# A change to a kernel

A Trainium2 kernel in Tile for eight cores. Each change is traced through the code before it is run; then its result is given, and at the end why.

## The inputs

From the reference program:

~~~python
D_MODEL = 1024
BATCH = 1
SEQ = 2048
DEPTH = 1
HEAD_DIM = 64
N_HEADS_A = 8
N_KV_A = 2
N_HEADS_B = 8
D_A = N_HEADS_A * HEAD_DIM
D_KV_A = N_KV_A * HEAD_DIM
D_B = N_HEADS_B * HEAD_DIM
D_MIX = D_A + D_B
D_IN = D_A + 2 * D_KV_A + 3 * D_B
D_FF = 4 * D_MODEL
D_PLE = 256
GRID_W = 64
ROPE_THETA = 10000.0
ROPE_HALF = HEAD_DIM // 2
Q_BLOCK = 128
DILATED_PATTERNS = ((128, 1), (512, 4), (2048, 16))
N_BUCKETS = 32
MAX_DISTANCE = 1024
EPS = 1e-6
NEG_BIG = -1e30
kernel_name = "hymba_axial_gqa_dilated_swa_encoder_layer"
_drawn_inputs = setup_float32
def setup_float32(seed: int = 0) -> dict:
    key = jax.random.key(0)
    ks = jax.random.split(key, 20)
    nrm = lambda k, shape, scale: jax.random.normal(k, shape, jnp.float32) * scale
    gain = lambda k, shape: 1.0 + 0.05 * jax.random.normal(k, shape, jnp.float32)
    return {
        "x": nrm(ks[0], (BATCH, SEQ, D_MODEL), 1.0),
        "p": nrm(ks[1], (DEPTH, BATCH, SEQ, D_PLE), 1.0),
        "w_in": nrm(ks[2], (DEPTH, D_MODEL, D_IN), D_MODEL ** -0.5),
        "g_attn_pre": gain(ks[3], (DEPTH, D_MODEL)),
        "g_q": gain(ks[4], (DEPTH, HEAD_DIM)),
        "g_k": gain(ks[5], (DEPTH, HEAD_DIM)),
        "g_out_a": gain(ks[6], (DEPTH, D_A)),
        "g_out_b": gain(ks[7], (DEPTH, D_B)),
        "w_out": nrm(ks[8], (DEPTH, D_MIX, D_MODEL), D_MIX ** -0.5),
        "g_attn_post": gain(ks[9], (DEPTH, D_MODEL)),
        "rel_bias": nrm(ks[10], (N_BUCKETS, N_HEADS_B), 0.5),
        "g_mlp_pre": gain(ks[11], (DEPTH, D_MODEL)),
        "w_ff1": nrm(ks[12], (DEPTH, D_MODEL, D_FF), D_MODEL ** -0.5),
        "w_ff2": nrm(ks[13], (DEPTH, D_FF, D_MODEL), D_FF ** -0.5),
        "g_mlp_post": gain(ks[14], (DEPTH, D_MODEL)),
        "g_ple": gain(ks[15], (DEPTH, D_MODEL)),
        "w_ple_gate": nrm(ks[16], (DEPTH, D_MODEL, D_MODEL), D_MODEL ** -0.5),
        "w_ple_proj": nrm(ks[17], (DEPTH, D_PLE, D_MODEL), D_PLE ** -0.5),
    }
def setup_float32(seed=0):
    import zlib
    import numpy as np
    out = dict(_drawn_inputs(seed))
    spreads = {}
    factors = {'g_ple': 23.875}
    for name, (base, spread) in spreads.items():
        noise = np.random.default_rng([zlib.crc32(name.encode()), seed]).standard_normal(out[name].shape)
        drawn = base * np.exp(spread * noise) if base else spread * noise
        out[name] = __import__('jax').numpy.asarray(drawn.astype(out[name].dtype))
    for name, factor in factors.items():
        out[name] = (out[name] * factor).astype(out[name].dtype)
    return out
def setup_inputs():
    return {k: jnp.asarray(v).astype(jnp.bfloat16) for k, v in setup_float32(0).items()}
~~~

## The kernel

This version passes the check below. Parts that the changes do not touch are left out, as marked.

~~~python
import contextlib
import math
import ml_dtypes
import numpy as np
import concourse.bass as bass
from concourse import mybir
BF = mybir.dt.bfloat16
F32 = mybir.dt.float32
ACT = mybir.ActivationFunctionType
ALU = mybir.AluOpType
AX = mybir.AxisListType
GROUPS = [list(range(8))]
EPS = 1e-6
# ... lines 14 to 40 left out
    return sel
def _rope():
    t = np.arange(2048)
    inv = (10000.0 ** (-np.arange(16, dtype=np.float32) / 16)).astype(np.float32)
# ... lines 45 to 51 stand in the diff
    x = ins["x"]
    dve, act, gps, pe, sp = nc.vector, nc.scalar, nc.gpsimd, nc.tensor, nc.sync
    c_ident = nc.inline_tensor(np.eye(128).astype(ml_dtypes.bfloat16), name="c_ident")
    c_sel = nc.inline_tensor(_bias_select().astype(ml_dtypes.bfloat16), name="c_sel")
    c_rope = nc.inline_tensor(_rope(), name="c_rope")
# ... lines 57 to 63 stand in the diff
        small = es.enter_context(tc.tile_pool(name="small", bufs=4))
        ffw = es.enter_context(tc.tile_pool(name="ffw", bufs=1))
        def bank(tag, shape, dtype=F32):
            return ps.tile(shape, dtype, tag=tag, name=tag, bufs=1)
        def unit(shape, dtype=F32):
            return ps.tile(shape, dtype, tag="u", name="u", bufs=2)
# ... lines 70 to 72 left out
        att = es_att.enter_context(tc.tile_pool(name="att", bufs=1, side="right"))
        es_proj = contextlib.ExitStack()
        early = es_proj.enter_context(tc.tile_pool(name="early", bufs=1))
        work = es_proj.enter_context(tc.tile_pool(name="work", bufs=2))
        w_in = ins["w_in"][0].rearrange("(k p) c -> p k c", p=128)
        xo = const.tile([128, 2, 1024], BF, name="xo")
# ... lines 79 to 81 left out
        sp.dma_start(out=w_kv[:], in_=w_in[:, :, 512:768])
        gcol = const.tile([128, 3, 8], BF, name="gcol")
        act.dma_start(out=gcol[:, 2], in_=ins["g_attn_pre"][0].rearrange("(k p) -> p k", p=128))
        ident = const.tile([128, 128], BF, name="ident")
        act.dma_start(out=ident[:], in_=c_ident[:, :])
        pid = sp.partition_id()
        kvh = pid // 4
        gqk = early.tile([128, 2, 64], BF, name="gqk")
# ... lines 90 to 99 stand in the diff
            o = bank("b", [128, 512])
            for _ in range(n):
                pe.matmul(o[:, 0:cols], lhsT=idle[:, 0:128], rhs=idle[:, 0:cols], start=True, stop=True)
        warm(10, 512)
        eps1 = const.tile([128, 2], F32, name="eps1")
        dve.memset(eps1[:, 0:1], EPS)
        dve.memset(eps1[:, 1:2], 64 * EPS)
        mhalf = const.tile([128, 1], F32, name="mhalf")
        dve.memset(mhalf[:], -0.5)
# ... lines 109 to 116 stand in the diff
                eng.tensor_mul(
                    out=t1[:, :, 32 * h : 32 * h + 32], in0=src[:, :, 0:32],
                    in1=g[:, :, 32 * h : 32 * h + 32].to_broadcast([128, n, 32]),
                )
            eng.tensor_mul(
                out=t2[:, :, 0:32], in0=src[:, :, 32:64], in1=gneg[:, which : which + 1, :].to_broadcast([128, n, 32])
            )
            eng.tensor_mul(out=t2[:, :, 32:64], in0=src[:, :, 32:64], in1=g[:, :, 0:32].to_broadcast([128, n, 32]))
        def norm_rope(v, t1, t2, shape, tag):
            sq = work.tile([128, *shape, 64], BF, name="sq" + tag)
            dve.tensor_mul(out=sq[:], in0=v, in1=v)
            s2 = small.tile([128, *shape], F32, name="s2" + tag)
            dve.tensor_reduce(out=s2[:], in_=sq[:], axis=AX.X, op=ALU.add)
            sf = s2[:].rearrange("p a b -> p (a b)") if len(shape) == 2 else s2[:]
            rsqrt(sf, sf, eps1[:, 1:2])
            a = work.tile([128, *shape, 64], BF, name="ra" + tag)
            b = work.tile([128, *shape, 64], BF, name="rb" + tag)
            e = (slice(None),) * (1 + len(shape))
            lo, hi = (*e, slice(0, 32)), (*e, slice(32, 64))
            dve.tensor_mul(out=a[:], in0=v, in1=t1)
            dve.tensor_mul(out=b[lo], in0=v[hi], in1=t2[lo])
# ... lines 138 to 147 stand in the diff
        kv_all = early.tile([128, 8, 520], BF, name="kv_all")
        dve.memset(kv_own[:, 256:520].rearrange("p (h t c) -> p t h c", h=2, t=2)[:, :, :, 64:66], 1.0)
        kv = bank("a", [128, 2, 256])
        cc = es_proj.enter_context(
            tc.collective(
                replica_groups=GROUPS, shared_outs=[*(e[:] for t in xT_all for e in t), kv_all[:]], sems=5
            )
        )
        def gather_x(t, e):
            dst = xT_all[t][e][:].rearrange("p r k c -> p r (k c)")
            sem = cc.sems[2 * t + e]
            inc = cc.remote_dma_broadcast_einops(
                dst, xT_own[t][e][:].rearrange("p k c -> p (k c)"), remote_sem=sem, repeat="R p f -> S p R f"
            )
            cc.wait_inc(sem, inc, acquire=[dst])
        xn, tps = [], []
        for t in T2:
            xn.append(work.tile([128, 1024], BF, name="xn"))
            ss = small.tile([128, 1], F32, name="ss")
# ... lines 167 to 172 stand in the diff
                pe.transpose(tps[t][k // 4][:, k % 4, :], xn[t][:, k * 128 : k * 128 + 128], ident[:])
            dve.tensor_tensor(
                out=xT_own[t][0][:], in0=tps[t][0][:], in1=gpre[:, 0:4].unsqueeze(2).to_broadcast([128, 4, 128]),
# ... lines 176 to 184 left out
        for t in T2:
            for k in range(8):
                pe.matmul(
                    kv[:, t, :], lhsT=xT_own[t][k // 4][:, k % 4, :], rhs=w_kv[:, k, :], start=k == 0, stop=k == 7
# ... lines 189 to 201 stand in the diff
        )
        act.copy(
            out=kv_own[:, 256:520].rearrange("p (h t c) -> p t h c", h=2, t=2)[:, :, :, 0:64],
# ... lines 205 to 211 left out
        for hh in T2:
            pe.transpose(tkk[:, hh, :], kvs[:, hh].rearrange("p t c -> p (t c)"), ident[:])
        dve.tensor_copy(out=kv_own[:, 0:256].rearrange("p (t c) -> p t c", t=2), in_=tkk[:])
        inc = cc.remote_dma_broadcast_einops(kv_all[:], kv_own[:], remote_sem=cc.sems[4], repeat="R p f -> S p R f")
# ... lines 216 to 232 stand in the diff
        for hh in T2:
            mp = bank("cd"[hh], [128, 512])
            pe.matmul(
                mp[:], lhsT=eb[:].to_broadcast([32, 128]), rhs=sel[:, hh * 512 : hh * 512 + 512],
                start=True, stop=True,
            )
# ... lines 239 to 252 stand in the diff
        md = mdram[:]
        sp.dma_start(out=m1[:], in_=bass.AP(md.tensor, md.offset + 127, [[1023, 128], [0, 4], [1, 256]]))
        sp.dma_start(out=m2[:], in_=bass.AP(md.tensor, md.offset + 384 + 127, [[1023, 128], [0, 4], [1, 256]]))
        sp.dma_start(out=m3[:], in_=bass.AP(md.tensor, md.offset + 768 + 127, [[1023, 128], [1, 128]]))
        w_out = w16("w_out")
        wo = ins["w_out"][0]
        sp.dma_start(out=w_out[0:64], in_=wo[0:512, :].rearrange("(h p) d -> p h d", p=64))
        sp.dma_start(out=w_out[64:128], in_=wo[512:1024, :].rearrange("(h p) d -> p h d", p=64))
        f1 = ins["w_ff1"][0].rearrange("(k p) f -> p k f", p=128)
        w_ff1 = []
        def load_ff1(c):
            w_ff1.append(w16("w_ff1"))
            for e in T2:
# ... lines 266 to 340 stand in the diff
        v2 = attb.tile([128, 4, 4, 66], BF, name="v2")
        v3 = attb.tile([128, 16, 66], BF, name="v3")
        vv = vdram[:].rearrange("(j p r) c -> r p j c", p=128, r=4)
        for rr in range(4):
            sp.dma_start(out=v2[:, rr], in_=vv[rr])
        sp.dma_start(out=v3[:], in_=vdram[:].rearrange("(p r) c -> p r c", r=16))
        go = const.tile([128, 8], BF, name="go")
        sp.dma_start(out=go[0:64], in_=ins["g_out_a"][0].rearrange("(h p) -> p h", p=64))
        sp.dma_start(out=go[64:128], in_=ins["g_out_b"][0].rearrange("(h p) -> p h", p=64))
        sp.dma_start(out=gcol[:, 0], in_=ins["g_mlp_pre"][0].rearrange("(k p) -> p k", p=128))
        sp.dma_start(out=gcol[:, 1], in_=ins["g_ple"][0].rearrange("(k p) -> p k", p=128))
# ... lines 352 to 362 stand in the diff
                b = t0 // 512
                m = min(n - c0, -(-((b + 1) * 512 - t0) // step))
                o = t0 - 512 * b
                pe.matmul(
                    ob[b][:, o : o + (m - 1) * step + 1 : step], lhsT=v, rhs=pt[:, c0 : c0 + m],
                    start=not started[b], stop=False, skip_group_check=True,
# ... lines 369 to 418 stand in the diff
                pe.transpose(tb[:, i // 2, i % 2, 0:65], obs[:, c0 : c0 + 128], ident[0:65, 0:65])
            rd = small.tile([128, 4, 2], F32, name="rd")
            dve.reciprocal(out=rd[:], in_=tb[:, :, :, 64])
# ... lines 422 to 426 left out
        late = es.enter_context(tc.tile_pool(name="late", bufs=1, reuse_waits="tile"))
        work = es.enter_context(tc.tile_pool(name="work2", bufs=2, reuse_waits="tile"))
        def mean_sq(src, n, dst, on_dve=False):
            junk = work.tile([128, 1024], BF, name="junk", bufs=1)
            j = junk[:, 0 : int(np.prod(src.shape[1:]))]
            if len(src.shape) == 3:
                j = j.rearrange("p (a b) -> p a b", a=src.shape[1])
            if on_dve:
                dve.scalar_tensor_tensor(j, src, 1 / n, src, ALU.mult, ALU.mult, accum_out=dst)
            else:
                act.activation(out=j, in_=src, func=ACT.Square, scale=n**-0.5, accum_out=dst)
        def transposed(src, tag):
            tp = bank(tag, [128, 8, 128], BF)
            for k in range(8):
                pe.transpose(tp[:, k, :], src[:, 128 * k : 128 * k + 128], ident[:])
            return tp
        def times_rows(dst, src, g):
            dve.tensor_tensor(out=dst, in0=src, in1=g.unsqueeze(2).to_broadcast([128, 8, 128]), op=ALU.mult)
        def mm512(o, lhsT, w, n, c):
            for k in range(n):
# ... lines 447 to 460 stand in the diff
            else:
                dve.scalar_tensor_tensor(v[:, 0:1], v[:, 0:1], bias, v[:, 1:2], ALU.add, ALU.add)
# ... lines 463 to 469 stand in the diff
        x3 = [late.tile([128, 8, 128], BF, name=f"x3{t}") for t in T2]
        fT = [late.tile([128, 32, 128], BF, name=f"fT{t}") for t in T2]
# ... lines 472 to 502 stand in the diff
                    for k in range(8):
                        pe.matmul(
                            pf[:, e, :], lhsT=w_ff1[f // 8][:, k, c0 : c0 + 128], rhs=x2[t][:, k, :],
# ... lines 506 to 516 stand in the diff
            for t in T2:
                for k in T2:
                    pe.transpose(tpp[:, t, k, :], po[:, t, 128 * k : 128 * k + 128], ident[:])
            dve.tensor_copy(out=poT[:], in_=tpp[:])
            for t in T2:
                for c in T2:
# ... lines 523 to 550 stand in the diff
        sp.dma_start(out=arrived[:], in_=yr[1][0:1, 0, 0:2])
        late2 = es.enter_context(tc.tile_pool(name="late2", bufs=1, side="right", reuse_waits="tile"))
        f2 = ins["w_ff2"][0].rearrange("(k p) d -> p k d", p=128)
        w_ff2 = []
        for c in range(4):
            w_ff2.append(late2.tile([128, 8, 1024], BF, name=f"w_ff2{c}") if c < 2 else w16("w_ff2"))
            for e in T2:
                sp.dma_start(
                    out=w_ff2[c][:, 4 * e : 4 * e + 4, :], in_=f2[:, 8 * c + 4 * e : 8 * c + 4 * e + 4, :]
# ... lines 560 to 594 stand in the diff
                sem = cc.sems[c if t == 0 else 2 + c]
                inc = cc.remote_dma_broadcast_einops(
                    every[t][:, :, cs], fin[t][:, cs], remote_sem=sem, repeat="R p f -> S p R f"
                )
                cc.wait_inc(sem, inc, acquire=[every[t][:, :, cs]])
# ... lines 600 to 610 stand in the diff
~~~

## The check

Each version is built for the chip and then run in the instruction-level simulator with its race detector on. The run must end, and the outputs must be finite and agree with the reference within bounds. A version can fail by a data race, a semaphore race, a deadlock, NaN or inf, wrong values, a read of memory that it has not written, or a refusal by the build. The simulator fills memory that was never written with NaN and refuses most reads of bytes that still belong to an earlier tile. Tile gives a tile its slot at its first write; tiles of one tag take their slots in the order in which the code first writes them, while other ready work may be reordered; a deadlock over slots is found when the kernel is built. The race detector takes semaphore waits and drains, with what follows from them, as order. Queue order serves between TensorE's matmuls and transposes, except in the row-tile case below; on another engine it does not order a compute instruction's write after an earlier compute instruction's read, whatever the distance. It also counts as data races, when nothing orders them, two engines on one PSUM bank and 32-partition quadrant, reads included; two matmuls from different row tiles of one tiling mode into one bank and quadrant; and two Pool instructions in which different Q7 cores both read or both write the same 16 partitions, the cores being counted from each operand's start partition. A wait on an engine's compute instruction covers its earlier compute instructions. Most reads of SBUF or PSUM bytes last written under another tensor's name are refused, padding included.

## Change 1, to the kernel above

~~~diff
--- before.py
+++ after.py
@@ -45,7 +45,9 @@
     ang = np.concatenate(
         [(t // 64)[:, None] * inv, (t % 64)[:, None] * inv], axis=-1
     ).astype(np.float32)
-    return (8 * np.concatenate([np.cos(ang), np.sin(ang)], -1)).astype(ml_dtypes.bfloat16)
+    tab = 8 * np.concatenate([np.cos(ang), np.sin(ang)], -1)
+    tab = tab.reshape(16, 128, 64).transpose(1, 0, 2).reshape(128, 1024)
+    return np.ascontiguousarray(tab).astype(ml_dtypes.bfloat16)
 def kernel(tc, ins, outs):
     nc = tc.nc
     out = outs[0]
@@ -57,7 +59,7 @@
     act.preload_act_table_set("natural_log_exp_and_others")
     T2 = range(2)
     with contextlib.ExitStack() as es:
-        es.enter_context(tc.manual_schedule(engines={mybir.EngineType.SP}))
+        es.enter_context(tc.manual_schedule())
         const = es.enter_context(tc.tile_pool(name="const", bufs=1))
         ps = es.enter_context(tc.psum_pool(name="ps", bufs=1))
         dram = es.enter_context(tc.tile_pool(name="dram", bufs=1, space=bass.MemoryType.DRAM))
@@ -90,10 +92,13 @@
         act.dma_start(out=gqk[:, 0], in_=ins["g_q"][0].partition_broadcast(128))
         act.dma_start(out=gqk[:, 1], in_=ins["g_k"][0].partition_broadcast(128))
         rown = early.tile([128, 2, 64], BF, name="rown")
-        sp.dma_start(out=rown[:], in_=c_rope[bass.ds(pid * 256, 256), :].rearrange("(t p) c -> p t c", p=128))
+        sp.dma_start(out=rown[:].rearrange("p t c -> p (t c)"), in_=c_rope[:, bass.ds(pid * 128, 128)])
         w_sb = early.tile([128, 8, 256], BF, name="w_sb")
-        for j, col in enumerate([pid * 64, pid * 64 + 1792, pid * 64 + 768, pid * 64 + 1280]):
-            sp.dma_start(out=w_sb[:, :, j * 64 : j * 64 + 64], in_=w_in[:, :, bass.ds(col, 64)])
+        cols = [pid * 64, pid * 64 + 1792, pid * 64 + 768, pid * 64 + 1280]
+        for j in T2:
+            sp.dma_start(out=w_sb[:, :, j * 64 : j * 64 + 64], in_=w_in[:, :, bass.ds(cols[j], 64)])
+        rope = early.tile([128, 16, 64], BF, name="rope")
+        sp.dma_start(out=rope[:].rearrange("p t c -> p (t c)"), in_=c_rope[:, :])
         idle = early.tile([128, 512], BF, name="idle")
         dve.memset(idle[:], 0.0)
         def warm(n, cols):
@@ -109,8 +114,15 @@
         def rsqrt(dst, src, bias):
             act.activation(out=dst, in_=src, func=ACT.Ln, bias=bias)
             act.activation(out=dst, in_=dst, func=ACT.Exp, scale=-0.5)
-        gneg = early.tile([128, 2, 32], BF, name="gneg")
-        dve.tensor_scalar_mul(gneg[:], gqk[:, :, 32:64], -1.0)
+        ka = att.tile([128, 2048], BF, name="ka")
+        kbz = att.tile([128, 2048], BF, name="kbz")
+        qkb = att.tile([128, 2048], BF, name="qkb")
+        va = att.tile([128, 16, 66], BF, name="va")
+        vb = att.tile([128, 16, 66], BF, name="vb")
+        dve.memset(ka[64:128, :], 0.0)
+        dve.memset(vb[:, :, 64:66], 1.0)
+        gpre = const.tile([128, 8], F32, name="gpre")
+        dve.tensor_copy(out=gpre[:], in_=gcol[:, 2])
         def rope_tables(eng, t1, t2, src, which, n):
             g = gqk[:, which : which + 1, :]
             for h in T2:
@@ -138,10 +150,6 @@
             dve.tensor_mul(out=b[hi], in0=v[lo], in1=t2[hi])
             dve.tensor_add(out=a[:], in0=a[:], in1=b[:])
             dve.tensor_mul(out=v, in0=a[:], in1=s2[:].unsqueeze(len(shape) + 1).to_broadcast([128, *shape, 64]))
-        gpre = const.tile([128, 8], F32, name="gpre")
-        dve.tensor_copy(out=gpre[:], in_=gcol[:, 2])
-        tk = early.tile([128, 2, 2, 64], BF, name="tk")
-        rope_tables(dve, tk[:, 0], tk[:, 1], rown[:], 1, 2)
         xT_own = [[early.tile([128, 4, 128], BF, name=f"xT_own{t}{e}") for e in T2] for t in T2]
         xT_all = [[early.tile([128, 8, 4, 128], BF, name=f"xT_all{t}{e}") for e in T2] for t in T2]
         kv_own = early.tile([128, 520], BF, name="kv_own")
@@ -167,6 +175,12 @@
             act.activation(out=xn[t][:], in_=xo[:, t, :], func=ACT.Square, scale=1 / 32, accum_out=ss[:])
             rsqrt(ss[:], ss[:], eps1[:, 0:1])
             dve.tensor_scalar_mul(xn[t][:], xo[:, t, :], ss[:])
+        gneg = early.tile([128, 2, 32], BF, name="gneg")
+        dve.tensor_scalar_mul(gneg[:], gqk[:, :, 32:64], -1.0)
+        tk = early.tile([128, 2, 2, 64], BF, name="tk")
+        rope_tables(dve, tk[:, 0], tk[:, 1], rown[:], 1, 2)
+        t1q = early.tile([128, 16, 64], BF, name="t1q")
+        t2q = early.tile([128, 16, 64], BF, name="t2q")
         for t in T2:
             tps.append([unit([128, 4, 128], BF) if t else bank("cd"[e], [128, 4, 128], BF) for e in T2])
             for k in range(8):
@@ -189,13 +203,14 @@
                 )
         passed = dram.tile([1, 2], BF, name="passed")
         sp.dma_start(out=passed[:], in_=xT_own[1][1][0:1, 0, 0:2])
-        rope = early.tile([128, 16, 64], BF, name="rope")
-        sp.dma_start(out=rope[:], in_=c_rope[:, :].rearrange("(t p) c -> p t c", p=128))
+        for j in (2, 3):
+            sp.dma_start(out=w_sb[:, :, j * 64 : j * 64 + 64], in_=w_in[:, :, bass.ds(cols[j], 64)])
         rb = early.tile([32, 1], BF, name="rb")
         sp.dma_start(out=rb[:], in_=ins["rel_bias"][:, bass.ds(pid, 1)])
         sel = early.tile([32, 1024], BF, name="sel")
         sp.dma_start(out=sel[:], in_=c_sel[:, :])
         warm(8, 512)
+        rope_tables(dve, t1q[:], t2q[:], rope[:], 0, 16)
         kvs = work.tile([128, 2, 2, 64], BF, name="kvs", bufs=1)
         dve.tensor_copy(
             out=kvs[:].rearrange("p h t c -> p t h c"), in_=kv[:, :, 0:128].rearrange("p t (h c) -> p t h c", h=2)
@@ -216,17 +231,110 @@
         cc.wait_inc(cc.sems[4], inc, acquire=[kv_all[:]])
         gather_x(1, 0)
         gather_x(1, 1)
-        t1q = early.tile([128, 16, 64], BF, name="t1q")
-        t2q = early.tile([128, 16, 64], BF, name="t2q")
-        rope_tables(gps, t1q[:], t2q[:], rope[:], 0, 16)
-        ka = att.tile([128, 2048], BF, name="ka")
-        dve.memset(ka[64:128, :], 0.0)
-        kbz = att.tile([128, 2048], BF, name="kbz")
-        qkb = att.tile([128, 2048], BF, name="qkb")
-        va = att.tile([128, 16, 66], BF, name="va")
-        vb = att.tile([128, 16, 66], BF, name="vb")
-        dve.memset(kbz[64:128, :], 0.0)
-        dve.memset(vb[:, :, 64:66], 1.0)
+        for t in T2:
+            sp.dma_start(
+                out=ka[0:64, :].rearrange("p (r t c) -> t p r c", r=8, t=2)[t],
+                in_=kv_all[64 * t : 64 * t + 64, :, bass.ds(kvh * 128, 128)],
+            )
+        sp.dma_start(
+            out=va[:].rearrange("p (r t) c -> p r (t c)", t=2), in_=kv_all[:, :, bass.ds(kvh * 132 + 256, 132)]
+        )
+        ys = [const.tile([128, 8, 128], BF, name=f"ys{t}") for t in T2]
+        yr = [const.tile([128, 8, 128], BF, name=f"yr{t}") for t in T2]
+        vdram = dram.tile([2048, 66], BF, name="vdram")
+        vdv = vdram[:].rearrange("(r t p) c -> t p r c", t=2, p=128)
+        def project(g, tags):
+            t, r0 = g // 2, 4 * (g % 2)
+            xt = xT_all[t]
+            tiles = slice(2 * r0 + t, 2 * r0 + t + 7, 2)
+            st = {}
+            def natural(k):
+                if k == 0:
+                    st["pq"] = bank(tags[0], [128, 4, 128])
+                for j in range(4):
+                    pe.matmul(
+                        st["pq"][:, j, :], lhsT=xt[k // 4][:, r0 + j, k % 4, :], rhs=w_sb[:, k, 0:128],
+                        start=k == 0 and j == 0, stop=False, skip_group_check=True,
+                    )
+                if k == 7:
+                    qd = st["qd"] = work.tile([128, 4, 128], BF, name="qd")
+                    dve.tensor_copy(out=qd[:, :, 0:64], in_=st["pq"][:, :, 0:64])
+                    act.copy(out=qd[:, :, 64:128], in_=st["pq"][:, :, 64:128])
+                    gps.tensor_copy(out=vb[:, tiles, 0:64], in_=qd[:, :, 64:128])
+                    sp.dma_start(out=vdv[t][:, r0 : r0 + 4, :], in_=vb[:, tiles, :])
+                    norm_rope(qd[:, :, 0:64], t1q[:, tiles], t2q[:, tiles], [4], "q")
+            def transposed_proj(k):
+                if k == 0:
+                    st["pb"] = bank("a", [128, 4, 128])
+                pe.matmul(
+                    st["pb"][:].rearrange("p r c -> p (r c)"), lhsT=w_sb[:, k, 128:256],
+                    rhs=xt[k // 4][:, r0 : r0 + 4, k % 4, :], start=k == 0, stop=k == 7,
+                )
+                if k == 7:
+                    cols = qkb[:].rearrange("p (r t c) -> t p r c", r=8, t=2)[t][:, r0 : r0 + 4, :]
+                    dve.tensor_copy(out=cols, in_=st["pb"][:])
+                    sp.dma_start(
+                        out=kbz[0:64, :].rearrange("p (r t c) -> t p r c", r=8, t=2)[t][:, r0 : r0 + 4, :],
+                        in_=cols[64:128],
+                    )
+            def queries():
+                tq = bank(tags[1], [128, 4, 128], BF)
+                for j in range(4):
+                    pe.transpose(tq[:, j, :], st["qd"][:, j, :], ident[:])
+                qas[g] = att.tile([128, 4, 128], BF, name="qa", bufs=4)
+                dve.tensor_copy(out=qas[g][:], in_=tq[:])
+            return (
+                [lambda k=k: natural(k) for k in range(8)], [lambda k=k: transposed_proj(k) for k in range(8)], [queries]
+            )
+        LAG = 2
+        pipe = []
+        def step(scores, weights, *fill):
+            scores()
+            pipe.append(weights)
+            if len(pipe) > LAG:
+                pipe.pop(0)()
+            for f in fill:
+                f()
+        def drain(*fill):
+            pipe.pop(0)()
+            for f in fill:
+                f()
+        def mixer_a(g):
+            t, r0 = g // 2, 4 * (g % 2)
+            st = {}
+            def scores(kp):
+                s = unit([128, 2, 512])
+                for e in T2:
+                    j = 2 * kp + e
+                    pe.matmul(
+                        s[:, e, :], lhsT=ka[:, 128 * j : 128 * j + 128],
+                        rhs=qas[g][:].rearrange("p a c -> p (a c)"), start=True, stop=True,
+                    )
+                st[kp] = att.tile([128, 2, 512], BF, name="pt", bufs=3)
+                act.activation(out=st[kp][:], in_=s[:], func=ACT.Exp, scale=0.125)
+            def weights(kp):
+                if kp == 0:
+                    st["o"] = bank("cd"[g % 2], [128, 4, 66])
+                oa = st["o"]
+                for e in T2:
+                    j = 2 * kp + e
+                    for i in range(4):
+                        pe.matmul(
+                            oa[:, i, 0:65], lhsT=st[kp][:, e, 128 * i : 128 * i + 128], rhs=va[:, j, 0:65],
+                            start=j == 0 and i == 0, stop=False, skip_group_check=True,
+                        )
+                if kp == 7:
+                    rd = small.tile([128, 4], F32, name="rda")
+                    dve.reciprocal(out=rd[:], in_=oa[:, :, 64])
+                    dve.tensor_mul(
+                        out=ys[t][:, r0 : r0 + 4, 0:64], in0=oa[:, :, 0:64],
+                        in1=rd[:].unsqueeze(2).to_broadcast([128, 4, 64]),
+                    )
+            return [((lambda k=k: scores(k)), (lambda k=k: weights(k))) for k in range(8)]
+        qas = [None] * 4
+        p0, p1, p2, p3 = project(0, "bc"), project(1, "dc"), project(2, "bd"), project(3, "bb")
+        for f in p0[0] + p0[1] + p1[0] + p0[2] + p1[1] + p1[2]:
+            f()
         eb = early.tile([32, 1], BF, name="eb")
         act.activation(out=eb[:], in_=rb[:], func=ACT.Exp)
         mrow = early.tile([128, 1024], BF, name="mrow")
@@ -239,14 +347,6 @@
             dve.tensor_copy(out=mrow[:, hh * 512 : hh * 512 + 512], in_=mp[:])
         mdram = dram.tile([128, 1024], BF, name="mdram")
         sp.dma_start(out=mdram[:], in_=mrow[:])
-        for t in T2:
-            sp.dma_start(
-                out=ka[0:64, :].rearrange("p (r t c) -> t p r c", r=8, t=2)[t],
-                in_=kv_all[64 * t : 64 * t + 64, :, bass.ds(kvh * 128, 128)],
-            )
-        sp.dma_start(
-            out=va[:].rearrange("p (r t) c -> p r (t c)", t=2), in_=kv_all[:, :, bass.ds(kvh * 132 + 256, 132)]
-        )
         m1 = att.tile([128, 4, 256], BF, name="m1")
         m2 = att.tile([128, 4, 256], BF, name="m2")
         m3 = att.tile([128, 128], BF, name="m3")
@@ -266,75 +366,11 @@
                 sp.dma_start(
                     out=w_ff1[c][:, 4 * e : 4 * e + 4, :], in_=f1[:, 4 * e : 4 * e + 4, c * 1024 : c * 1024 + 1024]
                 )
-        ys = [const.tile([128, 8, 128], BF, name=f"ys{t}") for t in T2]
-        yr = [const.tile([128, 8, 128], BF, name=f"yr{t}") for t in T2]
-        vdram = dram.tile([2048, 66], BF, name="vdram")
-        vdv = vdram[:].rearrange("(r t p) c -> t p r c", t=2, p=128)
-        def project(g):
-            t, r0 = g // 2, 4 * (g % 2)
-            xt = xT_all[t]
-            tiles = slice(2 * r0 + t, 2 * r0 + t + 7, 2)
-            pq = bank("bd"[g % 2], [128, 4, 128])
-            for k in range(8):
-                for j in range(4):
-                    pe.matmul(
-                        pq[:, j, :], lhsT=xt[k // 4][:, r0 + j, k % 4, :], rhs=w_sb[:, k, 0:128],
-                        start=k == 0 and j == 0, stop=False, skip_group_check=True,
-                    )
-            qd = work.tile([128, 4, 128], BF, name="qd")
-            dve.tensor_copy(out=qd[:, :, 0:64], in_=pq[:, :, 0:64])
-            act.copy(out=qd[:, :, 64:128], in_=pq[:, :, 64:128])
-            gps.tensor_copy(out=vb[:, tiles, 0:64], in_=qd[:, :, 64:128])
-            norm_rope(qd[:, :, 0:64], t1q[:, tiles], t2q[:, tiles], [4], "q")
-            pb = bank("a", [128, 4, 128])
-            for k in range(8):
-                pe.matmul(
-                    pb[:].rearrange("p r c -> p (r c)"), lhsT=w_sb[:, k, 128:256], rhs=xt[k // 4][:, r0 : r0 + 4, k % 4, :],
-                    start=k == 0, stop=k == 7,
-                )
-            tq = bank("bd"[g % 2], [128, 4, 128], BF)
-            for j in range(4):
-                pe.transpose(tq[:, j, :], qd[:, j, :], ident[:])
-            qa = att.tile([128, 4, 128], BF, name="qa", bufs=4)
-            dve.tensor_copy(out=qa[:], in_=tq[:])
-            sp.dma_start(out=vdv[t][:, r0 : r0 + 4, :], in_=vb[:, tiles, :])
-            cols = qkb[:].rearrange("p (r t c) -> t p r c", r=8, t=2)[t][:, r0 : r0 + 4, :]
-            dve.tensor_copy(out=cols, in_=pb[:])
-            sp.dma_start(
-                out=kbz[0:64, :].rearrange("p (r t c) -> t p r c", r=8, t=2)[t][:, r0 : r0 + 4, :],
-                in_=cols[64:128],
-            )
-            return qa
-        def mixer_a(g, qa):
-            t, r0 = g // 2, 4 * (g % 2)
-            oa = bank("cd"[g % 2], [128, 4, 66])
-            for kp in range(8):
-                s = unit([128, 2, 512])
-                for e in T2:
-                    j = 2 * kp + e
-                    pe.matmul(
-                        s[:, e, :], lhsT=ka[:, 128 * j : 128 * j + 128],
-                        rhs=qa[:].rearrange("p a c -> p (a c)"), start=True, stop=True,
-                    )
-                pt = att.tile([128, 2, 512], BF, name="pt", bufs=3)
-                act.activation(out=pt[:], in_=s[:], func=ACT.Exp, scale=0.125)
-                for e in T2:
-                    j = 2 * kp + e
-                    for i in range(4):
-                        pe.matmul(
-                            oa[:, i, 0:65], lhsT=pt[:, e, 128 * i : 128 * i + 128], rhs=va[:, j, 0:65],
-                            start=j == 0 and i == 0, stop=False, skip_group_check=True,
-                        )
-            rd = small.tile([128, 4], F32, name="rda")
-            dve.reciprocal(out=rd[:], in_=oa[:, :, 64])
-            dve.tensor_mul(
-                out=ys[t][:, r0 : r0 + 4, 0:64], in0=oa[:, :, 0:64],
-                in1=rd[:].unsqueeze(2).to_broadcast([128, 4, 64]),
-            )
-        qas = [project(0), project(1)]
-        mixer_a(0, qas[0])
         load_ff1(0)
-        qas += [project(2), project(3)]
+        fill = p2[0] + p2[1] + p2[2] + p3[0] + p3[1] + p3[2]
+        a0, a1 = mixer_a(0), mixer_a(1)
+        for n, u in enumerate(a0 + a1[:4]):
+            step(*u, *fill[3 * n : 3 * n + 3])
         es_proj.close()
         es_b = contextlib.ExitStack()
         attb = es_b.enter_context(tc.tile_pool(name="attb", bufs=1, side="right"))
@@ -352,11 +388,15 @@
         grow = const.tile([128, 2, 1024], BF, name="grow")
         sp.dma_start(out=grow[:, 0], in_=ins["g_attn_post"][0].partition_broadcast(128))
         sp.dma_start(out=grow[:, 1], in_=ins["g_mlp_post"][0].partition_broadcast(128))
-        for c in range(1, 4):
+        for c in (1, 2):
             load_ff1(c)
-        ob = [bank(t, [65, 512]) for t in "abcd"]
+        for u in a1[4:]:
+            step(*u)
+        ob = []
         started = [False] * 4
         def pv(v, pt, lo, n, step):
+            if not ob:
+                ob.extend(bank(t, [65, 512]) for t in "abcd")
             c0 = 0
             while c0 < n:
                 t0 = lo + c0 * step
@@ -369,50 +409,67 @@
                 )
                 started[b] = True
                 c0 += m
-        def band(k_of, q_of, v_of, n_of, m, step):
-            s = unit([128, 4, 256])
-            pt = att.tile([128, 4, 256], BF, name="pt", bufs=3)
+        def band(k_of, q_of, v_of, n_of, m, step_):
             lim = [n_of(j) for j in range(4)]
-            for j, (a0, a1) in enumerate(lim):
-                q0 = q_of(j) + step * a0
-                pe.matmul(
-                    s[:, j, a0:a1], lhsT=kbz[:, k_of(j) : k_of(j) + 127 * step + 1 : step],
-                    rhs=qkb[:, q0 : q0 + step * (a1 - a0 - 1) + 1 : step], start=True, stop=True,
-                )
-            f = slice(lim[0][0], 768 + lim[3][1])
-            sf, pf, mf = (z[:].rearrange("p a b -> p (a b)") for z in (s, pt, m))
-            act.activation(out=pf[:, f], in_=sf[:, f], func=ACT.Exp, scale=0.125)
-            dve.tensor_mul(out=pf[:, f], in0=pf[:, f], in1=mf[:, f])
-            for j, (a0, a1) in enumerate(lim):
-                pv(v_of(j), pt[:, j, a0:a1], q_of(j) + step * a0, a1 - a0, step)
-        for u in range(4):
+            st = {}
+            def scores():
+                s = unit([128, 4, 256])
+                pt = st["pt"] = att.tile([128, 4, 256], BF, name="pt", bufs=3)
+                for j, (a0, a1) in enumerate(lim):
+                    q0 = q_of(j) + step_ * a0
+                    pe.matmul(
+                        s[:, j, a0:a1], lhsT=kbz[:, k_of(j) : k_of(j) + 127 * step_ + 1 : step_],
+                        rhs=qkb[:, q0 : q0 + step_ * (a1 - a0 - 1) + 1 : step_], start=True, stop=True,
+                    )
+                f = slice(lim[0][0], 768 + lim[3][1])
+                sf, pf, mf = (z[:].rearrange("p a b -> p (a b)") for z in (s, pt, m))
+                act.activation(out=pf[:, f], in_=sf[:, f], func=ACT.Exp, scale=0.125)
+                dve.tensor_mul(out=pf[:, f], in0=pf[:, f], in1=mf[:, f])
+            def weights():
+                for j, (a0, a1) in enumerate(lim):
+                    pv(v_of(j), st["pt"][:, j, a0:a1], q_of(j) + step_ * a0, a1 - a0, step_)
+            return scores, weights
+        def comb(u):
+            st = {}
+            def scores():
+                s = unit([128, 8, 128])
+                pt = st["pt"] = att.tile([128, 8, 128], BF, name="pt", bufs=3)
+                for jj in range(8):
+                    rr = 8 * u + jj
+                    pe.matmul(
+                        s[:, jj, :], lhsT=kbz[:, rr : rr + 2033 : 16], rhs=qkb[:, rr : rr + 2033 : 16],
+                        start=True, stop=True,
+                    )
+                act.activation(out=pt[:], in_=s[:], func=ACT.Exp, scale=0.125)
+                dve.tensor_mul(out=pt[:], in0=pt[:], in1=m3[:].unsqueeze(1).to_broadcast([128, 8, 128]))
+            def weights():
+                for jj in range(8):
+                    rr = 8 * u + jj
+                    pv(v3[:, rr, 0:65], st["pt"][:, jj, :], rr, 128, 16)
+            return scores, weights
+        units_b = [
             band(
-                lambda j: 512 * u + 128 * j, lambda j: 512 * u + 128 * j - 64, lambda j: vb[:, 4 * u + j, 0:65],
-                lambda j: (64 if 4 * u + j == 0 else 0, 192 if 4 * u + j == 15 else 256), m1, 1,
-            )
-        for rr in range(4):
+                lambda j, u=u: 512 * u + 128 * j, lambda j, u=u: 512 * u + 128 * j - 64,
+                lambda j, u=u: vb[:, 4 * u + j, 0:65],
+                lambda j, u=u: (64 if 4 * u + j == 0 else 0, 192 if 4 * u + j == 15 else 256), m1, 1,
+            )
+            for u in range(4)
+        ]
+        units_b += [
             band(
-                lambda j: rr + 512 * j, lambda j: rr + 512 * j - 256, lambda j: v2[:, rr, j, 0:65],
+                lambda j, r=r: r + 512 * j, lambda j, r=r: r + 512 * j - 256, lambda j, r=r: v2[:, r, j, 0:65],
                 lambda j: (64 if j == 0 else 0, 192 if j == 3 else 256), m2, 4,
             )
-        for u in T2:
-            s = unit([128, 8, 128])
-            pt = att.tile([128, 8, 128], BF, name="pt", bufs=3)
-            for jj in range(8):
-                rr = 8 * u + jj
-                pe.matmul(
-                    s[:, jj, :], lhsT=kbz[:, rr : rr + 2033 : 16], rhs=qkb[:, rr : rr + 2033 : 16],
-                    start=True, stop=True,
-                )
-            act.activation(out=pt[:], in_=s[:], func=ACT.Exp, scale=0.125)
-            dve.tensor_mul(out=pt[:], in0=pt[:], in1=m3[:].unsqueeze(1).to_broadcast([128, 8, 128]))
-            for jj in range(8):
-                rr = 8 * u + jj
-                pv(v3[:, rr, 0:65], pt[:, jj, :], rr, 128, 16)
+            for r in range(4)
+        ]
+        units_b += [comb(u) for u in T2]
+        for u in units_b:
+            step(*u)
         obs = attb.tile([65, 2048], BF, name="obs")
-        for b in range(4):
-            dve.tensor_copy(out=obs[:, 512 * b : 512 * b + 512], in_=ob[b][:])
-        for hh in T2:
+        def finish_b1():
+            for b in (2, 0, 1, 3):
+                dve.tensor_copy(out=obs[:, 512 * b : 512 * b + 512], in_=ob[b][:])
+        def finish_b2(hh):
             tb = bank("ab"[hh], [128, 4, 2, 66], BF)
             for i in range(8):
                 c0 = 1024 * hh + 128 * i
@@ -447,14 +504,16 @@
                 pe.matmul(
                     o[:], lhsT=lhsT(k), rhs=w(k)[:, 512 * c : 512 * c + 512], start=k == 0, stop=k == n - 1
                 )
-        def residual(o, g, bias, res, dst):
-            v = small.tile([128, 2], F32, name="v")
-            og = work.tile([128, 1024], F32, name="og")
-            for c in T2:
-                mean_sq(o[c][:], 1024, v[:, c : c + 1])
-                dve.tensor_mul(
-                    out=og[:, 512 * c : 512 * c + 512], in0=o[c][:], in1=grow[:, g, 512 * c : 512 * c + 512]
-                )
+        def residual_stats(st, o, c, g):
+            if c == 0:
+                st["v"] = small.tile([128, 2], F32, name="v")
+                st["og"] = work.tile([128, 1024], F32, name="og")
+            mean_sq(o[:], 1024, st["v"][:, c : c + 1])
+            dve.tensor_mul(
+                out=st["og"][:, 512 * c : 512 * c + 512], in0=o[:], in1=grow[:, g, 512 * c : 512 * c + 512]
+            )
+        def residual_sum(st, g, bias, res, dst):
+            v = st["v"]
             if g == 0:
                 dve.tensor_add(out=v[:, 0:1], in0=v[:, 0:1], in1=v[:, 1:2])
                 rsqrt(v[:, 0:1], v[:, 0:1], bias)
@@ -463,7 +522,7 @@
                 gps.tensor_tensor(out=v[:, 0:1], in0=v[:, 0:1], in1=mhalf[:], op=ALU.pow)
             for c in T2:
                 cs = slice(512 * c, 512 * c + 512)
-                dve.scalar_tensor_tensor(dst[:, cs], og[:, cs], v[:, 0:1], res[:, cs], ALU.mult, ALU.add)
+                dve.scalar_tensor_tensor(dst[:, cs], st["og"][:, cs], v[:, 0:1], res[:, cs], ALU.mult, ALU.add)
         h1 = [late.tile([128, 1024], BF, name=f"h1{t}") for t in T2]
         h2 = [late.tile([128, 1024], BF, name=f"h2{t}") for t in T2]
         x2 = [late.tile([128, 8, 128], BF, name=f"x2{t}") for t in T2]
@@ -472,31 +531,37 @@
         e1 = [late.tile([128, 1], F32, name=f"e1{t}") for t in T2]
         ppj = late.tile([128, 2, 1024], BF, name="ppj")
         def post_attention(t, tags):
-            v = small.tile([128, 2], F32, name="vy")
-            for a in T2:
-                mean_sq(yr[t][:, :, 64 * a : 64 * a + 64], 512, v[:, a : a + 1], t == 0)
-            rsqrt(v[:], v[:], eps1[:, 0:1])
-            yn = work.tile([128, 8, 128], BF, name="yn")
-            for a in T2:
-                dve.tensor_scalar_mul(
-                    yn[:, :, 64 * a : 64 * a + 64], yr[t][:, :, 64 * a : 64 * a + 64], v[:, a : a + 1]
-                )
-            tp = transposed(yn[:].rearrange("p a b -> p (a b)"), tags[0])
-            yT = work.tile([128, 8, 128], BF, name="yT")
-            times_rows(yT[:], tp[:], go[:])
-            o = []
-            for c in T2:
-                o.append(bank(tags[1 - c], [128, 512]))
-                mm512(o[c], lambda k: yT[:, k, :], lambda k: w_out[:, k, :], 8, c)
-            residual(o, 0, eps1[:, 0:1], xo[:, t, :], h1[t])
-            tp = transposed(h1[t], tags[0])
-            times_rows(x2[t][:], tp[:], gcol[:, 0, :])
-            mean_sq(h1[t][:], 1024, e1[t][:], True)
-            dve.tensor_scalar_add(e1[t][:], e1[t][:], EPS)
-            dve.tensor_mul(out=e1[t][:], in0=e1[t][:], in1=e1[t][:])
-            dve.tensor_scalar_mul(e1[t][:], e1[t][:], EPS)
+            st = {}
+            def norms():
+                v = small.tile([128, 2], F32, name="vy")
+                for a in T2:
+                    mean_sq(yr[t][:, :, 64 * a : 64 * a + 64], 512, v[:, a : a + 1], t == 0)
+                rsqrt(v[:], v[:], eps1[:, 0:1])
+                st["yn"] = work.tile([128, 8, 128], BF, name="yn")
+                for a in T2:
+                    dve.tensor_scalar_mul(
+                        st["yn"][:, :, 64 * a : 64 * a + 64], yr[t][:, :, 64 * a : 64 * a + 64], v[:, a : a + 1]
+                    )
+            def turn():
+                tp = transposed(st["yn"][:].rearrange("p a b -> p (a b)"), tags[0])
+                st["yT"] = work.tile([128, 8, 128], BF, name="yT")
+                times_rows(st["yT"][:], tp[:], go[:])
+            def out_proj(c):
+                st[c] = bank(tags[1 - c], [128, 512])
+                mm512(st[c], lambda k: st["yT"][:, k, :], lambda k: w_out[:, k, :], 8, c)
+                residual_stats(st, st[c], c, 0)
+            def add():
+                residual_sum(st, 0, eps1[:, 0:1], xo[:, t, :], h1[t])
+            def turn2():
+                tp = transposed(h1[t], tags[0])
+                times_rows(x2[t][:], tp[:], gcol[:, 0, :])
+                mean_sq(h1[t][:], 1024, e1[t][:], True)
+                dve.tensor_scalar_add(e1[t][:], e1[t][:], EPS)
+                dve.tensor_mul(out=e1[t][:], in0=e1[t][:], in1=e1[t][:])
+                dve.tensor_scalar_mul(e1[t][:], e1[t][:], EPS)
+            return norms, turn, lambda: out_proj(0), lambda: out_proj(1), add, turn2
         def ff1(t, tags):
-            for f in range(0, 32, 4):
+            def piece(f):
                 pf = bank(tags[(f // 4) % len(tags)], [128, 4, 128])
                 for e in range(4):
                     c0 = 128 * ((f + e) % 8)
@@ -506,11 +571,9 @@
                             start=k == 0, stop=k == 7,
                         )
                 rl = work.tile([128, 4, 128], BF, name="rl")
-                if t == 0:
-                    dve.tensor_scalar_max(rl[:], pf[:], 0.0)
-                else:
-                    act.activation(out=rl[:], in_=pf[:], func=ACT.Relu)
+                act.activation(out=rl[:], in_=pf[:], func=ACT.Relu)
                 dve.tensor_mul(out=fT[t][:, f : f + 4, :], in0=rl[:], in1=rl[:])
+            return [lambda f=f: piece(f) for f in range(0, 32, 4)]
         def p_projection(tags):
             poT = const.tile([128, 2, 2, 128], BF, name="poT")
             tpp = bank(tags[0], [128, 2, 2, 128], BF)
@@ -523,28 +586,39 @@
                     pq = bank(tags[c], [128, 512])
                     mm512(pq, lambda k: poT[:, t, k, :], lambda k: w_ple[:, k, :], 2, c)
                     act.activation(out=ppj[:, t, 512 * c : 512 * c + 512], in_=pq[:], func=ACT.Copy, scale=0.5)
-        def ff2(t, tags):
-            o = []
-            for c in T2:
-                o.append(bank(tags[c], [128, 512]))
-                mm512(o[c], lambda k: fT[t][:, k, :], lambda k: w_ff2[k // 8][:, k % 8, :], 32, c)
-            return o
+        def ff2(o, t, c, ks):
+            for k in ks:
+                pe.matmul(
+                    o[:], lhsT=fT[t][:, k, :], rhs=w_ff2[k // 8][:, k % 8, 512 * c : 512 * c + 512],
+                    start=k == 0, stop=k == 31,
+                )
+        es_cc = contextlib.ExitStack()
+        cc = es_cc.enter_context(tc.collective(replica_groups=GROUPS, shared_outs=[y[:] for y in yr], sems=2))
+        passed2 = dram.tile([1, 2], BF, name="passed2")
         w_ple = late.tile([128, 2, 1024], BF, name="w_ple")
-        sp.dma_start(out=w_ple[:], in_=ins["w_ple_proj"][0].rearrange("(k p) d -> p k d", p=128))
         po = const.tile([128, 2, 256], BF, name="po")
-        sp.dma_start(out=po[:], in_=ins["p"][0, 0].rearrange("(t p) d -> p t d", p=128))
-        with tc.collective(replica_groups=GROUPS, shared_outs=[y[:] for y in yr], sems=2) as cc:
-            def swap(t):
-                inc = cc.remote_dma_broadcast_einops(
-                    yr[t][:], ys[t][:], remote_sem=cc.sems[t], rearrange="R p S f -> S p R f"
-                )
-                cc.wait_inc(cc.sems[t], inc, acquire=[yr[t][:]])
-            mixer_a(1, qas[1])
-            swap(0)
-            post_attention(0, "ab")
-            mixer_a(2, qas[2])
-            mixer_a(3, qas[3])
-            swap(1)
+        def swap(t):
+            inc = cc.remote_dma_broadcast_einops(
+                yr[t][:], ys[t][:], remote_sem=cc.sems[t], rearrange="R p S f -> S p R f"
+            )
+            cc.wait_inc(cc.sems[t], inc, acquire=[yr[t][:]])
+            if t == 0:
+                sp.dma_start(out=passed2[:], in_=yr[0][0:1, 0, 0:2])
+                sp.dma_start(out=w_ple[:], in_=ins["w_ple_proj"][0].rearrange("(k p) d -> p k d", p=128))
+                sp.dma_start(out=po[:], in_=ins["p"][0, 0].rearrange("(t p) d -> p t d", p=128))
+                load_ff1(3)
+        post0, post1 = post_attention(0, "ab"), post_attention(1, "cd")
+        fills = {
+            1: [finish_b1],
+            4: [lambda: finish_b2(0), lambda: finish_b2(1), lambda: swap(0)],
+            9: [post0[0]], 11: [post0[1]], 13: [post0[2]], 14: [post0[3]], 15: [post0[4]],
+        }
+        for n, u in enumerate(mixer_a(2) + mixer_a(3)):
+            step(*u, *fills.get(n, []))
+        drain()
+        drain()
+        swap(1)
+        es_cc.close()
         es_b.close()
         es_att.close()
         arrived = dram.tile([1, 2], BF, name="arrived")
@@ -560,35 +634,43 @@
                 )
         w_gate = w16("w_gate")
         sp.dma_start(out=w_gate[:], in_=ins["w_ple_gate"][0].rearrange("(k p) d -> p k d", p=128))
-        post_attention(1, "cd")
-        ff1(0, "ab")
         p_projection("cd")
-        ff1(1, "cdab")
+        post0[5]()
+        f10 = ff1(0, "ab")
+        for n in range(8):
+            f10[n]()
+            for k in {1: [0], 2: [1], 3: [2, 3], 4: [4], 6: [5]}.get(n, []):
+                post1[k]()
+        for n, f in enumerate(ff1(1, "cdab")):
+            f()
         every = [w16("every") for _ in T2]
         cc = es.enter_context(
             tc.collective(replica_groups=GROUPS, shared_outs=[e[:] for e in every], sems=6)
         )
+        gple = const.tile([128, 8], F32, name="gple")
+        dve.tensor_copy(out=gple[:], in_=gcol[:, 1])
         fin = h1
-        def tail(t, o, tags, n):
-            residual(o, 1, e1[t][:], h1[t], h2[t])
-            for e in T2:
+        def tail(t, tags, n):
+            st = {}
+            def turn(e):
                 tp = unit([128, 4, 128], BF)
                 for k in range(4):
                     pe.transpose(tp[:, k, :], h2[t][:, 512 * e + 128 * k : 512 * e + 128 * k + 128], ident[:])
                 (act.copy if e and t else dve.tensor_copy)(out=x3[t][:, 4 * e : 4 * e + 4], in_=tp[:])
-            v = small.tile([128, 2], F32, name="v3")
-            for e in T2:
-                mean_sq(h2[t][:, 512 * e : 512 * e + 512], 256, v[:, e : e + 1])
-            dve.scalar_tensor_tensor(v[:, 0:1], v[:, 0:1], 4 * EPS, v[:, 1:2], ALU.add, ALU.add)
-            gps.tensor_tensor(out=v[:, 0:1], in0=v[:, 0:1], in1=mhalf[:], op=ALU.pow)
+            def scale():
+                v = st["v"] = small.tile([128, 2], F32, name="v3")
+                for e in T2:
+                    mean_sq(h2[t][:, 512 * e : 512 * e + 512], 256, v[:, e : e + 1])
+                dve.scalar_tensor_tensor(v[:, 0:1], v[:, 0:1], 4 * EPS, v[:, 1:2], ALU.add, ALU.add)
+                gps.tensor_tensor(out=v[:, 0:1], in0=v[:, 0:1], in1=mhalf[:], op=ALU.pow)
             w = 1024 // n
-            for c in range(n):
+            def gate(c):
                 cs = slice(w * c, w * c + w)
                 o = bank(tags[c % len(tags)], [128, w])
                 for k in range(8):
                     pe.matmul(o[:], lhsT=x3[t][:, k, :], rhs=w_gate[:, k, cs], start=k == 0, stop=k == 7)
                 th = work.tile([128, w], BF, name="th")
-                act.activation(out=th[:], in_=o[:], func=ACT.Tanh, scale=v[:, 0:1])
+                act.activation(out=th[:], in_=o[:], func=ACT.Tanh, scale=st["v"][:, 0:1])
                 gp = work.tile([128, w], F32, name="gp")
                 dve.scalar_tensor_tensor(gp[:], th[:], 1.0, ppj[:, t, cs], ALU.add, ALU.mult)
                 dve.tensor_add(out=fin[t][:, cs], in0=gp[:], in1=h2[t][:, cs])
@@ -600,11 +682,33 @@
                 sp.dma_start(
                     out=out[0].rearrange("(r t p) d -> t p r d", r=8, t=2)[t][:, :, cs], in_=every[t][:, :, cs]
                 )
-        gple = const.tile([128, 8], F32, name="gple")
-        dve.tensor_copy(out=gple[:], in_=gcol[:, 1])
+            return turn, scale, gate
         for k in range(8):
             dve.tensor_scalar_mul(w_gate[:, k, :], w_gate[:, k, :], gple[:, k : k + 1])
-        o0 = ff2(0, "ab")
-        tail(0, o0, "ab", 2)
-        o1 = ff2(1, "cd")
-        tail(1, o1, "abcd", 4)
+        st0, st1 = {}, {}
+        for c in T2:
+            o = bank("ab"[c], [128, 512])
+            ff2(o, 0, c, range(32))
+            residual_stats(st0, o, c, 1)
+        residual_sum(st0, 1, e1[0][:], h1[0], h2[0])
+        turn, scale, gate = tail(0, "ab", 2)
+        o = bank("c", [128, 512])
+        ff2(o, 1, 0, range(0, 14))
+        turn(0)
+        turn(1)
+        scale()
+        ff2(o, 1, 0, range(14, 22))
+        gate(0)
+        ff2(o, 1, 0, range(22, 32))
+        residual_stats(st1, o, 0, 1)
+        gate(1)
+        o = bank("d", [128, 512])
+        ff2(o, 1, 1, range(32))
+        residual_stats(st1, o, 1, 1)
+        residual_sum(st1, 1, e1[1][:], h1[1], h2[1])
+        turn, scale, gate = tail(1, "abcd", 4)
+        turn(0)
+        turn(1)
+        scale()
+        for c in range(4):
+            gate(c)
~~~

### Trace

1. The diff, hunk by hunk.
 - `_rope` returns [128, 1024], partition first. `manual_schedule()` now covers all engines.
 - The `w_sb` (columns 0 and 1 early, 2 and 3 later) and `rope` loads move; the `rown` load stays in place with a new slice.
 - `ka, kbz, qkb, va, vb` are created early, with memsets. `gpre`, `gneg`, `tk`, `t1q`, `t2q` move, and the full rope table goes from Pool to DVE.
 - The `ka` and `va` loads, `project` and `mixer_a` move up and become lists of closures. Banks a, b, c, d, tags `qd`, `qa`, `pt`, `u`.
 - `step`/`drain` with LAG 2 interleave scores and weights. `ob` is made lazily.
 - `band`, `comb`, `finish_b1`, `finish_b2`, `post_attention`, `ff1`, `ff2` and `tail` are split. The collective for `yr` becomes `es_cc`, and `load_ff1(3)` moves into `swap(0)`.

2. Rope layout. Row 128*i + p of the old table becomes partition p, columns 64*i to 64*i+63. Core pid owns tiles 2*pid and 2*pid+1, which are columns 128*pid to 128*pid+127: exactly `c_rope[:, bass.ds(pid * 128, 128)]`. For pid 7 the end is 1024. The full load gives `rope[p, i, :]` for tile i, as before. Closed.

3. `w_sb`. `cols[0]` and `cols[1]` fill columns 0 to 127, and j = 2, 3 fill 128 to 255 under the same tile. `natural` reads `w_sb[:, k, 0:128]` and `transposed_proj` reads `128:256`; both come after all four loads in program order, and Tile supplies the waits. The inner `cols = qkb[:]...` is local to its closure. Closed.

4. Rope tables. `gneg` is written before both `rope_tables` calls, `gqk` comes by DMA, and `rope` is loaded before the DVE call. `t1q` and `t2q` are SBUF tiles on DVE. Closed.

5. The removed block, item by item. It held these fills:
 - `dve.memset(ka[64:128, :], 0.0)`
 - `dve.memset(kbz[64:128, :], 0.0)`
 - `dve.memset(vb[:, :, 64:66], 1.0)`

 The added block holds `dve.memset(ka[64:128, :], 0.0)` and `dve.memset(vb[:, :, 64:66], 1.0)`. The `kbz` fill has no counterpart. Question: does another line write partitions 64 to 127 of `kbz`?

6. Every writer of `kbz` in the new code. `kbz = att.tile([128, 2048], BF, name="kbz")` only names it. The one write is in `transposed_proj`: `out=kbz[0:64, :].rearrange(...)[t][:, r0 : r0 + 4, :]`, with source `cols[64:128]`. Over g = 0..3 it covers (t, r0) = (0,0), (0,4), (1,0), (1,4): all 2048 columns, but partitions 0 to 63 only. Lines left out are the same in both versions; `kbz` is now created in an added hunk. The left-out ranges after it (176 to 184, 205 to 211, 422 to 426 in the old numbering) sit in the `xT_own`, `kvs` and mixer-end code. Ranges before the old creation point could not have named `kbz` in the old version, and 422 to 426 comes after the first band reads.

7. Readers. `band.scores` has `lhsT=kbz[:, k_of(j) : k_of(j) + 127 * step_ + 1 : step_]`, all 128 partitions. First unit, u = 0, j = 0: k_of = 0, so `kbz[:, 0:128]`, against `qkb` from column -64 + 64 = 0, 192 columns wide. Contraction is over 128 partitions. Middle, r = 1: `kbz[:, 1:510:4]`; last, `comb(1)`, rr = 15: `kbz[:, 15:2048:16]`. All read rows 64 to 127. Those rows of `qkb` hold the B keys, not zeros, and even a zero there would not cancel a NaN.

8. Who owns those bytes? `att` is the pool on the right side opened before `early` and `work`; lines 70 to 72 just before it are left out. No printed pool lies earlier on that side, so nothing printed writes there. The simulator's fill there is NaN, and a read of it is one of memory that was never written. The old `kbz` memset was what made the 64 lower rows count alone. The finding stands on every schedule.

9. Does anything fail earlier? PSUM first. Projections 0 and 1 run as p0[0] (b), p0[1] (a), p1[0] (d), p0[2] (c), p1[1] (a), p1[2] (c); each bank is copied out by an earlier-issued DVE or ACT instruction. Then `mp` uses c and d. Mixer 0 takes c at n = 2. The fill has 34 closures at three a step: p2[2] is index 16, in step 5, on bank d; mixer 1 first writes d at n = 10. p3 uses b and a. No cycle appears.

10. `pt` with three slots: scores n reuses the slot of n-3, whose weights were popped at step n-1. `unit` has two slots, freed by the Exp issued straight after the matmuls. `qas[2]` and `qas[3]` are written in fills before mixers 2 and 3. `qd` has two slots: p2's needs p0's, finished at p0[2]. Closed.

11. Lazy `ob`. After `a1[4:]` the pipe holds two A weights; units_b[0] and [1] pop them, and units_b[2] pops the first B weights, when c and d have been read out. At n = 1 of mixers 2 and 3 the last B weights have been popped and `finish_b1` follows. Mixer 2 writes c at n = 2, mixer 3 writes d at n = 10, `finish_b2` uses a and b at n = 4, and post0 uses a and b from n = 11. Closed.

12. Pools and order. `project` reads the name `work` while it is still the early pool; all fills end before `es_proj.close()`. `swap(0)` follows `finish_b2`, so `ys[0]` is whole; `swap(1)` follows both drains. The weight tiles keep their order: w_out, ff1 0 to 3, w_ff2, w_gate, every. `w16` slot count is left out; the order is unchanged, and no printed line shows a slot cycle.

13. Tail. `ff2` on c for t = 1 is interleaved with gates on a and b, and d follows; `v` and `og` persist in `st1`. `w_gate` is scaled before any gate. Operands are legal: Pool touches only SBUF tiles such as `qd`, `vb`, `v`, `mhalf`. Closed.

14. Weighing. One fault is certain: `kbz[64:128]` is read by the first band matmul and written by no printed line. Its effect would be NaN scores, through Exp into `pt`, `ob` and the output, so NaN is the neighbouring label. The first event is the read of unwritten memory itself, which comes before any NaN result. Forecast: failure by a read of memory never written.

Verdict before the run: it reads memory that it has not written, or goes out of bounds (chance of passing: 3 in 100).

### Result

The version read memory that it had not written, or went out of bounds.

~~~text
concourse.bass_interp.WorkerFailure: Worker process crashed during simulation: 1 (exit code 1), 2 (exit code 1), 3 (exit code 1), 4 (exit code 1), 5 (exit code 1), 6 (exit code 1), 7 (exit code 1), 8 (exit code 1)
Worker 1 raised RuntimeError: Attempt to read data for sbuf tensor kbz_160 (id: 18) accessed memory that's partially uninitialized
(The other workers' errors are in this exception's `raised`, and on stderr.)
~~~

## Trying a fix

Steps 5 to 8 of the trace found this fault. The message's `kbz_160` (id: 18) is the tile `kbz`, and "partially uninitialized" fits its unfilled partitions 64 to 127. The repair supplies the dropped zeros before any band read; the early block of fills suits `kbz`.

~~~diff
--- before.py
+++ after.py
@@ -121,4 +121,5 @@
         vb = att.tile([128, 16, 66], BF, name="vb")
         dve.memset(ka[64:128, :], 0.0)
+        dve.memset(kbz[64:128, :], 0.0)
         dve.memset(vb[:, :, 64:66], 1.0)
         gpre = const.tile([128, 8], F32, name="gpre")
~~~

The memset fills partitions 64 to 127 and the four DMAs of `transposed_proj` fill 0 to 63, so every read of `kbz` finds written bytes, and zeros again cancel rows 64 to 127 of `qkb`. The fill is on DVE, disjoint from the DMAs, and takes no new space. What remains is a race or wrong value in the later units, the swaps or the tail, which the first run may have stopped too early to show. Chance of passing: 86 in 100.

The patched version passed the check.

The run confirms that the added memset supplies the missing zeros and that the later units, the swaps and the tail hold no second fault that the check finds; the patched version was not run on a chip. The patch cures the fault and gives up no part of the change. The same line could also stand later, before the first band matmul, such as after the `ka` and `va` loads (not run).

## Why change 1 failed

The rule that decides the case is the stated check: the simulator refuses an ordinary matmul's read of operand bytes that were never written. Before the change, the memset in the removed block protected the band and comb matmuls.

A chip would be harmed (not run): the Trainium skill's TensorE page gives a matmul as `lhsT.T @ rhs`, and rows 64 to 127 of `qkb` hold the B keys, so whatever lay in those `kbz` rows is multiplied by them and added to the scores.

The trace in hindsight. The forecast before the first run was right. Step 5 decided it by listing the old fills against the new ones; steps 6 and 7 confirmed it. Step 12 left the `w16` slot count open and rested on the unchanged order, and step 6 reasoned about left-out ranges. The patched version's pass settles for this check, build and simulator together, the doubts of steps 9 to 13 on banks, slots and pools, since it differs from the failing version only in one fill.

To carry over. When a change moves tile allocations together with their constant fills, match every removed memset to an added one, and compare the partitions written with those that each later instruction reads, a matmul's contraction rows included.
